# A change to a kernel

A Trainium2 kernel in raw Bass. Each change is traced through the code before it is run; then its result is given, and at the end why.

## The inputs

From the reference program:

~~~python
D_MODEL = 1024
BATCH = 1
SEQ = 512
DEPTH = 1
N_META = 16
BLOCK = 128
PAD = BLOCK - N_META
CHUNK = 64
HG_HEADS = D_MODEL // 128
HG_DK = 128
HG_DV = 128
HG_KDIM = HG_HEADS * HG_DK
HG_WIDTH = HG_HEADS * HG_DV
DA_HEADS = D_MODEL // 128
DA_D = 64
DA_WIDTH = DA_HEADS * 2 * DA_D
ROPE_DIM = DA_D // 4
ROPE_THETA = 500000.0
EPS = 1e-6
PROJ_SIZES = (HG_KDIM, HG_KDIM, HG_WIDTH, HG_WIDTH,
              DA_WIDTH, DA_WIDTH, DA_WIDTH, DA_WIDTH, D_MODEL, D_MODEL)
PROJ_WIDTH = sum(PROJ_SIZES)
kernel_name = "hgrn2_diffattn_gated_hybrid"
_drawn_inputs = setup_inputs
def setup_inputs(seed: int = 0) -> dict:
    key = jax.random.key(seed)
    ks = jax.random.split(key, 14)
    f32 = jnp.float32
    nrm = lambda k, shape, s: jax.random.normal(k, shape, f32) * s
    return {
        "x": nrm(ks[0], (BATCH, SEQ, D_MODEL), 1.0),
        "meta_tokens": nrm(ks[1], (N_META, D_MODEL), 1.0),
        "norm_g": 1.0 + nrm(ks[2], (DEPTH, D_MODEL), 0.02),
        "w_in": nrm(ks[3], (DEPTH, D_MODEL, PROJ_WIDTH), D_MODEL ** -0.5),
        "hg_lb_logits": nrm(ks[4], (DEPTH + 1, HG_KDIM), 0.5),
        "hg_norm_g": 1.0 + nrm(ks[5], (DEPTH, HG_DV), 0.02),
        "da_lambda": nrm(ks[6], (DEPTH, 4, DA_D), 0.1),
        "da_norm_g": 1.0 + nrm(ks[7], (DEPTH, 2 * DA_D), 0.02),
        "w_branch_a": nrm(ks[8], (DEPTH, HG_WIDTH, D_MODEL), HG_WIDTH ** -0.5),
        "w_branch_b": nrm(ks[9], (DEPTH, DA_WIDTH, D_MODEL), DA_WIDTH ** -0.5),
        "w_out": nrm(ks[10], (DEPTH, D_MODEL, D_MODEL), D_MODEL ** -0.5),
        "final_g": 1.0 + nrm(ks[11], (D_MODEL,), 0.02),
    }
def setup_inputs(seed=0):
    import zlib
    import numpy as np
    out = dict(_drawn_inputs(seed))
    spreads = {}
    factors = {'norm_g': 3.44, 'hg_norm_g': 8.0, 'da_norm_g': 8.0, 'final_g': 2.827}
    for name, (base, spread) in spreads.items():
        noise = np.random.default_rng([zlib.crc32(name.encode()), seed]).standard_normal(out[name].shape)
        drawn = base * np.exp(spread * noise) if base else spread * noise
        out[name] = __import__('jax').numpy.asarray(drawn.astype(out[name].dtype))
    for name, factor in factors.items():
        out[name] = (out[name] * factor).astype(out[name].dtype)
    return out
~~~

## The kernel

This version passes the check below. Parts that the changes do not touch are left out, as marked.

~~~python
from dataclasses import dataclass
import numpy as np
import concourse.bass as bass
from concourse import mybir
F32 = mybir.dt.float32
F32R = mybir.dt.float32r
BF16 = mybir.dt.bfloat16
U8 = mybir.dt.uint8
ALU = mybir.AluOpType
ACT = mybir.ActivationFunctionType
AX = mybir.AxisListType
P = 128
D = 1024
SEQ = 512
META = 16
TOK = META + SEQ
KT = D // P
HEADS = D // P
CH = SEQ // P
NT = CH + 1
EPS = 1e-6
LAM_INIT = 0.2
DA_D = 64
SCALE = DA_D ** -0.5
ROPE_DIM = DA_D // 4
ROPE_THETA = 500000.0
NEG = -1e30
# ... lines 28 to 34 stand in the diff
SLOTS = 7
UNIT_SLOTS = 4
SLOT_OF = (0, 2, 3, 1)
SETS = 2
UNITS = 4
PARTS = 7
PAIRS = ((HI, HZ), (AV, AZ), (HF, HQ), (AK, AQ))
PAIRS_A_HEAD = len(PAIRS)
PART_ORDER = (0, 1, 4, 5, 3, 6, 2)
T_ORDER = (1, 5, 2, 4)
BY_VECTOR = (0, 1, 5, 6)
BY_DMA = (3, 2, 4)
FIRST = 2 * UNITS
UNITS_END = FIRST + 2 * UNITS
GATES = KT - 2
HEAD_PAIRS = PAIRS_A_HEAD * HEADS - 2
ALL_PAIRS = HEAD_PAIRS + GATES
B0 = UNITS_END + PARTS * ALL_PAIRS + 1
OPENED = 2 * UNITS
LOWS_OPENED = UNITS + 1
ORDER = [(d, 0) for d in range(4)] + [(d, 1) for d in range(4)] + [(d, j) for d in range(4, KT) for j in range(2)]
BRANCH_UNITS = len(ORDER)
ALL_UNITS = BRANCH_UNITS + 8
Y_BANKS = ((1, 0, 2, 3), (4, 5, 6, 7))
OUT_BANKS = ((1, 4, 0, 5), (2, 6, 3, 7))
SLOTS_FIRST = 8 * UNITS + 4 * PARTS - 2
SLOTS_A_HEAD = 2 * PARTS * PAIRS_A_HEAD
HG_STEPS = ["l1", "l2", "l4", "l8", "l16", "l32", "l64", "keys", "values", "sums", "out", "turn"]
AT_STEPS = ["s0", "s1", "values", "t0", "s2", "a0", "t1", "a1", "t2", "s3", "a2", "t3", "a3", "turn"]
HG, AT = len(HG_STEPS), len(AT_STEPS)
FIRST_HG_AT = dict(zip(HG_STEPS, (2, 6, 10, 14, 17, 20, 23, 27, 29, 31, 35, 51)))
FIRST_AT_AT = dict(zip(AT_STEPS, (16, 16, 28, 31, 32, 34, 34, 36, 37, 40, 43, 48, 50, 57)))
HG_AT = dict(zip(HG_STEPS, (2, 7, 11, 14, 18, 22, 25, 28, 30, 33, 35, 52)))
AT_AT = dict(zip(AT_STEPS, (27, 27, 28, 33, 33, 35, 35, 37, 37, 39, 42, 46, 48, 55)))
@dataclass(frozen=True)
class Pair:
    q: object
    set: int
    loads: object
    gate: int = 0
    fours: object = 0
    adds: object = 0
def pair_of(h, p):
    q, loads = PAIRS_A_HEAD * h - 2 + p, 2 * h + 2 + p // 2
    if p % PAIRS_A_HEAD == PAIRS_A_HEAD - 1:
        return Pair(q, p % 2, loads, 0, h + 1 + p // PAIRS_A_HEAD)
    return Pair(q, p % 2, loads, 0, 0, (PAIRS_A_HEAD - 1) * h + p - 1)
def gate_pair(n):
    return Pair(HEAD_PAIRS + n, n % 2, 2 * HEADS + 2 + n // 2, n, HEADS + n + 1)
def constants():
    ident = np.eye(P, dtype=np.float32)
    q, k = np.arange(P)[:, None], np.arange(P)[None, :]
    bias = np.zeros((P, SEQ), np.float32)
    bias[:, SEQ - P:] = np.where(k <= q, np.float32(0), np.float32(NEG))
# ... lines 89 to 104 left out
    return {"c_ident": ident, "c_bias": bias, "c_masks": masks, "c_rope": rope}
def build(nc, x, meta_tokens, norm_g, w_in, lb_logits, hg_norm_g, da_lambda, da_norm_g,
# ... lines 107 to 141 left out
    ident, o = at("ident", [P, P], F32, o)
# ... lines 143 to 173 left out
    rows_in, o2 = at("rows_in", [2 * HEADS + 2, P], F32, o2)
# ... lines 175 to 189 left out
    lbt = cols(2 * HEADS + 2)
    f_mul, f_neg, f_add, e_0, e_1, e_m = (cols(HEADS) for _ in range(6))
# ... lines 192 to 195 left out
    ps = nc.alloc_psum_tensor("ps", [P, 8, 512], F32)
    def bank(i):
        return ps[:, i, :]
# ... lines 199 to 203 left out
    ident_in, norm_in, meta_in, rows_ready, tables_in = (sem(n) for n in (
        "ident_in", "norm_in", "meta_in", "rows_ready", "tables_in"))
# ... lines 206 to 210 left out
    hi_ready, lo_ready, w_used = sem("hi_ready"), sem("lo_ready"), sem("w_used")
# ... lines 212 to 229 left out
    v_pre, a_pre, g_pre, pe_pre = sem("v_pre"), sem("a_pre"), sem("g_pre"), sem("pe_pre")
    x_half = sem("x_half")
    u_ready_hi, u_ready_lo = sem("u_ready_hi"), sem("u_ready_lo")
    x_squared, x_ms, x_rstd, x_normed, x_turned = (sem(n) for n in (
        "x_squared", "x_ms", "x_rstd", "x_normed", "x_turned"))
# ... lines 235 to 249 left out
    def used(pr, j):
        return UNITS_END + PARTS * pr.q + PART_ORDER.index(j) + 1 + (PARTS if j == 4 else 0)
    def blk(a, i):
        return a[:, i // 2, i % 2 * BLK:(i % 2 + 1) * BLK]
    def part_at(a, j):
        return blk(a, PART_ORDER.index(j))
# ... lines 256 to 274 left out
    def unit_hi(act, r, loads, slot, free, negate=False):
        act.wait_ge(w_loaded[r], 16 * loads)
        if free is not None:
            act.wait_ge(w_used, free)
        act.activation(w_hi[:, slot, :], raw_at(r), ACT.Copy).then_inc(hi_ready, 1)
        if negate:
            act.activation(w_lo[:, slot, :], raw_at(r), ACT.Copy, scale=-1.0).then_inc(unit_neg, 1)
    def unit_lo(eng, n, r, slot, ready):
        eng.wait_ge(hi_ready, n)
        eng.tensor_tensor(w_lo[:, slot, :], raw_at(r), w_hi[:, slot, :].bitcast(F32), ALU.subtract).then_inc(ready, 1)
    def part_hi(act, pr, *js):
        for j in js:
            if j == 5:
                act.wait_ge(sum2_made, pr.q + 1)
            elif j == 6:
                act.wait_ge(sum4_made, pr.q + 1)
            elif j == 1:
                act.wait_ge(s1_added[pr.set], sets_done(pr))
            elif j == 2:
                act.wait_ge(s3_added[pr.set], sets_done(pr))
            elif j == 4:
# ... lines 296 to 327 left out
    def hg(h, step):
        return HG * (h + 1) + HG_STEPS.index(step) + 1
    def atn(h, step):
        return AT * (h + 1) + AT_STEPS.index(step) + 1
# ... lines 332 to 342 left out
    with block:
        @block.sync
        def _(sp):
# ... lines 346 to 379 left out
            for i in range(CH):
# ... lines 381 to 383 left out
                elif i == 1:
                    columns(0, HF, 0)
            columns(0, HQ, 1)
            sp.dma_start(rows_in[0:2 * HEADS, :], lb_logits.rearrange("r (h p) -> (r h) p", p=P)) \
                .then_inc(rows_ready, 16)
            sp.dma_start(rows_in[2 * HEADS:2 * HEADS + 1, :], hg_norm_g).then_inc(rows_ready, 16)
            sp.dma_start(rows_in[2 * HEADS + 1:2 * HEADS + 2, :], da_norm_g).then_inc(rows_ready, 16)
# ... lines 391 to 398 left out
            sp.wait_ge(lo_ready, 1)
            columns(0, HI, 0)
            sp.wait_ge(lo_ready, 2)
            columns(0, HZ, 1)
            sp.wait_ge(lo_ready, 3)
            columns(0, AV, 2)
            sp.wait_ge(lo_ready, 4)
            columns(0, AZ, 3)
            sp.wait_ge(lo_ready, LOWS_OPENED)
# ... lines 408 to 414 left out
            with sp.Fori(0, HEADS - 2) as i:
                loads_of_head(i + 1, False)
            loads_of_head(HEADS - 1, True)
            for n in range(GATES):
                before = gate_pair(n - 2) if n >= 2 else pair_of(HEADS - 1, n + 2)
# ... lines 420 to 422 left out
            for u, (d, j) in enumerate(ORDER):
# ... lines 424 to 429 left out
                else:
                    sp.wait_ge(lo_ready, LOWS_OPENED + u - 3)
                load(u % 4, (w_branch_a, w_branch_b)[j][d:d + 1, :, :])
            for half in range(2):
                for c in range(4):
                    u = BRANCH_UNITS + 4 * half + c
                    sp.wait_ge(lo_ready, LOWS_OPENED + u - 3)
# ... lines 437 to 446 left out
        def _(pool):
# ... lines 448 to 451 left out
            for n, i in enumerate(X_ORDER):
# ... lines 453 to 482 left out
                for pr, after, ahead in ((p_0, p_1_, p_2), (p_1_, p_2, p_3)):
                    add_part(pr, 4)
                    add_part(after, 3)
                    add_s3(ahead)
                    add_part(after, 2)
                    add_s1(ahead)
                second_half_of(h)
            def second_half_of(h):
                p_2, p_3, p_4, p_5 = (pair_of(h, 2), pair_of(h, 3), pair_of(h + 1, 0), pair_of(h + 1, 1))
                add_part(p_2, 4)
                rstd_pow(2 * h + 1)
                add_s3(p_4)
                add_part(p_3, 3)
                add_s1(p_4)
                add_part(p_3, 2)
                rstd_pow(2 * h + 2)
                add_part(p_4, 3)
                add_s3(p_5)
                add_part(p_4, 2)
                add_s1(p_5)
            add_unit(0, 1, 1)
            add_unit(1, 2, 2)
            add_unit(2, 3, 3)
            p_2, p_3 = pair_of(0, 2), pair_of(0, 3)
            add_s3(p_2)
            add_s1(p_2)
            add_part(p_2, 3)
            add_s3(p_3)
            add_part(p_2, 2)
            add_s1(p_3)
            second_half_of(0)
            with pool.Fori(0, HEADS - 1) as i:
                head(i + 1)
            for n in range(2, GATES):
                add_s3(gate_pair(n))
                add_s1(gate_pair(n))
            for j in BY_DMA:
                pool.wait_ge(part_added[j], 16 * (3 * HEADS - 2 if j == 4 else HEAD_PAIRS + 1))
            for r in range(SETS):
                pool.wait_ge(s3_added[r], sets_done(gate_pair(GATES - SETS + r)))
                pool.wait_ge(s1_added[r], sets_done(gate_pair(GATES - SETS + r)))
            pool.drain()
            for t in range(CH):
                pool.wait_ge(o_ms, t + 1)
                pool.tensor_tensor(rstd[:, t:t + 1], ms[:, t:t + 1], half_neg[:, 0:1], ALU.pow).then_inc(o_rstd, 1)
        @block.tensor
        def _(pe):
            def three(dst, w, rhs, start, stop):
                pe.matmul(dst, w[0], rhs[0], start=start, stop=False, skip_group_check=True)
                pe.matmul(dst, w[0], rhs[1], start=False, stop=False, skip_group_check=True)
                return pe.matmul(dst, w[1], rhs[0], start=False, stop=stop, skip_group_check=True)
            def turn_x(n):
                i = X_ORDER[n]
                if n == 0:
# ... lines 537 to 546 stand in the diff
                                         ident[0:META, 0:META])
                    else:
                        if (n, k) == (0, KT // 2):
                            pe.wait_ge(x_normed, 1)
                        t = pe.transpose(bank(4 + 2 * (i % 2) + k // 4)[:, (k % 4) * P:(k % 4 + 1) * P],
                                         x_in[:, i, k * P:(k + 1) * P], ident[:, :])
                t.then_inc(x_turned, 1)
            def recurrent_out(s, b):
                if s == 1:
                    t = bank(2)[:, b * HALF:(b + 1) * HALF]
                else:
                    t = ps[:, b, b * META:META + HALF]
                return t.rearrange("p (c t) -> p c t", t=P) if b else t
            def recurrent_in(s, b, k):
                if b:
                    return tuple(backwards(a, k) for a in (uT_hi, uT_lo))
                return tuple(a[:, k, META if s == 1 else 0:META + HALF] for a in (uT_hi, uT_lo))
            def section(s, slot, ks):
                for k in ks:
                    w = tuple(a[:, slot, k * P:(k + 1) * P] for a in (w_hi, w_lo))
                    if s in (0, 1, 4):
                        for b in range(2):
                            last = three(recurrent_out(s, b), w, recurrent_in(s, b, k), k == 0 and (s, b) != (1, 1),
                                         k == KT - 1)
                    elif s % 2 == 0:
                        for b in range(2):
                            rhs = tuple(a[:, k, b * (TOK // 2):(b + 1) * (TOK // 2)] for a in (uT_hi, uT_lo))
                            last = three(PAIR[:, b, :], w, rhs, k == 0, k == KT - 1)
                    else:
                        rhs = tuple(a[:, k, META:TOK] for a in (uT_hi, uT_lo))
                        last = three(bank(2), w, rhs, k == 0, k == KT - 1)
                    if k % 4 == 3:
                        last.then_inc(w_used, 1)
            def unit(j, k):
                if k == 0:
                    if j == 0:
                        pe.wait_ge(lo_ready, LOWS_OPENED)
                        pe.wait_ge(sec_taken, UNITS - 1)
                    else:
                        pe.wait_ge(unit_added[j - 1], 16)
                    if j == 1:
                        pe.wait_ge(sec_taken, UNITS)
                    elif j == 2:
                        pe.wait_ge(sec_taken, UNITS + 1)
                    elif j == 3:
                        pe.wait_ge(gate_ready, 3)
                section(4 + j, j, [k])
            def part(pr, j, half, meta):
                from_ = 0 if meta else META
                if half == 0:
                    pe.wait_ge(*low_done(pr, j))
                    if j == 0 and not (isinstance(pr.q, int) and pr.q == 0):
                        pe.wait_ge(c11_taken, pr.q)
                    elif j == 1 and not (isinstance(pr.q, int) and pr.q == 0):
                        pe.wait_ge(c12_out, pr.q)
                    elif j == 5:
                        pe.wait_ge(seeded, pr.q + 1)
                    elif j == 2:
                        pe.wait_ge(p50_saved, pr.q + 1)
                    elif j == 6:
                        pe.wait_ge(p1_saved, pr.q + 1)
                    elif j == 4:
                        pe.wait_ge(c22_out, pr.q + 1)
                for k in (2 * half, 2 * half + 1):
                    if j in (0, 3):
                        dst = bank(0)[:, from_:META + HALF]
                        rhs = tuple(a[:, (0 if j == 0 else KT // 2) + k, from_:META + HALF] for a in (uT_hi, uT_lo))
                    elif j == 6:
                        dst = bank(2)[:, 0:HALF]
                        rhs = tuple(a[:, KT // 2 + k, META + HALF:TOK] for a in (uT_hi, uT_lo))
                    else:
                        dst = bank(2)[:, 0:HALF] if j == 1 else chain_of(pr)
                        rhs = tuple(a[:, T_ORDER.index(j), k, :] for a in (t_hi, t_lo))
                    w = tuple(part_at(a, j)[:, k * P:(k + 1) * P] for a in (w_hi, w_lo))
                    last = three(dst, w, rhs, j in (0, 1) and k == 0, k == KT // 2 - 1)
                if half == 1:
                    last.then_inc(w_used, skipped(pr, j) + 1)
            def skipped(pr, j):
                if isinstance(pr.q, int) and (pr.q, j) == (0, 1):
                    return 1
                return 0
            def first_pairs(step):
                steps = [(pair_of(0, 2), j) for j in PART_ORDER if j != 4]
                steps += [(pair_of(0, 2) if j == 4 else pair_of(0, 3), j) for j in PART_ORDER]
                pr, j = steps[step // 2]
                if step == 0:
                    pe.wait_ge(sec_taken, UNITS + 2)
                elif step == 2:
                    pe.wait_ge(gate_ready, 4)
                if pr.q == 0 and step % 2 == 0 and j in T_ORDER:
                    pe.wait_ge(t_ready, T_ORDER.index(j) + 1)
                part(pr, j, step % 2, True)
            def half_section(s, half):
                pe.wait_ge(lo_ready, s + 1)
                pe.wait_ge(u_ready_lo, (3, NT)[half])
                for k in range(KT):
                    last = three(recurrent_out(s, half), tuple(a[:, s + 3 & 3, k * P:(k + 1) * P] for a in (w_hi, w_lo)),
                                 recurrent_in(s, half, k), k == 0, k == KT - 1)
                    if half == 1 and k % 4 == 3:
                        last.then_inc(w_used, 1)
# ... lines 647 to 660 stand in the diff
                pe.wait_ge(lo_ready, s + 1)
                pe.wait_ge(sec_taken, s - 1)
                section(s, s + 3 & 3, range(KT))
            def level(h, e):
                dst = bank(level_bank(e))
                if e == 1:
                    pe.wait_ge(k_ready, h + 1)
                    pe.wait_ge(og_ready, 2 * h + 1)
                    for c in range(CH):
                        mm = pe.matmul(ps[:, B_S + c // 2, (c % 2) * 192:(c % 2 + 1) * 192],
                                       kk[:, META + c * P:META + (c + 1) * P], q_1[:, c, :], start=True, stop=True)
                    mm.then_inc(hg_done, 1)
                    return
                pe.wait_ge(lvl_ready, 7 * h + e - 1)
                if e > 3:
                    pe.wait_ge(lvl_taken, 7 * h + e - 2)
                elif e == 3:
                    pe.wait_ge(og_ready, 2 * h + 2)
                if e == 7:
                    if isinstance(h, int) and h == 0:
                        pe.wait_ge(sec_taken, UNITS + 1)
                    else:
                        pe.wait_ge(c11_taken, pair_of(h, 0).q + 1)
                    pe.transpose(dst[0:META, 256:256 + P], vT_a[:, 0:META], ident[:, :])
                m = LEVELS[e - 1]
                for i in range(CH // 2):
                    mm = pe.matmul(walk(dst, i * P // 2, (P, 2), (m, P // (2 * m)), (1, m)),
                                   k_mix[:, i, :],
                                   walk(qq[:, i * P:], m, (HALF - m, 2), (2 * m, P // (2 * m)), (1, m)),
                                   start=True, stop=True)
                mm.then_inc(hg_done, 1)
            def keys_token_major(h):
                pe.wait_ge(lvl_ready, 7 * h + 7)
                pe.wait_ge(lvl_taken, 7 * h + 7)
                for c in range(CH - 1):
                    pe.transpose(bank(B_A)[:, c * P:(c + 1) * P],
                                 kk[:, META + c * P:META + (c + 1) * P], ident[:, :])
                pe.transpose(bank(B_A)[0:META, (CH - 1) * P:], kk[:, 0:META], ident[:, :]).then_inc(hg_done, 1)
            def values_token_major(vT, b, done):
                for c in range(CH):
                    mm = pe.transpose(bank(b)[:, c * P:(c + 1) * P],
                                      vT[:, META + c * P:META + (c + 1) * P], ident[:, :])
                mm.then_inc(done, 1)
            def state_sums(h):
                pe.wait_ge(va_ready, h + 1)
                g = bank(B_A)
                for c in range(CH - 1):
                    pe.matmul(g[:, (c + 1) * P:(c + 2) * P], k_tok[:, c, :], v_a[:, c, :], start=True, stop=True)
                pe.matmul(g[:, 0:P], k_tok[:, CH - 1, :], v_a[:, CH, :], start=True, stop=True) \
                    .then_inc(hg_done, 1)
            def outputs(h):
                pe.wait_ge(st_ready, h + 1)
                if not (isinstance(h, int) and h == 0):
                    pe.wait_ge(c21_taken, pair_of(h, 1).q + 1)
# ... lines 715 to 719 left out
            def turn(h, branch, b, done):
# ... lines 721 to 723 left out
                for c in range(CH):
                    dst = bank(b)[:, c * P:(c + 1) * P]
                    mm = pe.transpose(dst[:, ::-1] if branch == 0 and c >= CH // 2 else dst, on[:, c, :], ident[:, :])
                mm.then_inc(done, 1)
            def scores(h, b):
# ... lines 729 to 731 left out
                elif b > 1:
# ... lines 733 to 754 left out
            def turn_probs(h, b):
                pe.wait_ge(p_ready, 4 * h + b + 1)
                p = e1[:, b % 2, :]
                if b == 0:
                    pe.wait_ge(vb_ready, h + 1)
                    pe.transpose(bank(B_T)[0:META, 256:256 + P], vT_b[:, 0:META], ident[:, :])
                else:
                    pe.wait_ge(pT_ready, 4 * h + b)
                for j in range(b + 1):
                    pe.transpose(bank(B_T)[:, j * P:(j + 1) * P], p[:, META + j * P:META + (j + 1) * P],
                                 ident[:, :])
                dst = bank(B_T if b < CH - 1 else B_A)[0:META, 3 * P:]
                pe.transpose(dst, p[:, 0:META], ident[:, :]).then_inc(at_done, 1)
# ... lines 768 to 832 left out
            with pe.Fori(0, HEADS - 2) as i:
                head(i + 1, False)
            head(HEADS - 1, True)
            for n in range(GATES):
                if n == 0:
                    pe.wait_ge(og_ready, 2 * HEADS + 1)
                    pe.wait_ge(nb_ready, 4 * HEADS)
                for j in PART_ORDER:
                    for half in range(2):
                        if j != 4:
                            part(gate_pair(n), j, half, False)
                        elif n > 0:
                            part(gate_pair(n - 1), j, half, False)
                        else:
                            part(pair_of(HEADS - 1, PAIRS_A_HEAD - 1), j, half, False)
            branches = (oa_hi, oa_lo), (ob_hi, ob_lo)
            pe.wait_ge(oalo_ready, 4)
            for u, (d, j) in enumerate(ORDER):
                if u == 0:
                    pe.wait_ge(c21_taken, ALL_PAIRS - 1)
                elif u == 1:
                    pe.wait_ge(c11_taken, ALL_PAIRS)
                elif u == 2:
                    pe.wait_ge(c12_out, ALL_PAIRS)
                elif u == 3:
                    pe.wait_ge(c21_taken, ALL_PAIRS)
                elif (d, j) == (0, 1):
# ... lines 860 to 862 left out
                pe.wait_ge(lo_ready, LOWS_OPENED + u + 1)
# ... lines 864 to 868 left out
                    for half in range(2):
                        part(gate_pair(GATES - 1), 4, half, False)
            pe.wait_ge(y_taken, 2 * KT - 4)
            def project(j, c, t):
                for k in range(2):
                    mt = tuple(a[:, 2 * c + k, t * P:(t + 1) * P] for a in (m_hi, m_lo))
                    ws = tuple(a[:, SLOT_OF[c], 512 * k:512 * (k + 1)] for a in (w_hi, w_lo))
                    last = three(bank(OUT_BANKS[j][t]), mt, ws, c == 0 and k == 0, c == 3 and k == 1)
                return last
            for c in range(4):
                pe.wait_ge(lo_ready, LOWS_OPENED + BRANCH_UNITS + c + 1)
                pe.wait_ge(mlo_ready, 2 * c + 2)
                for t in range(CH):
                    last = project(0, c, t)
                    if c == 3 and t < CH - 1:
                        last.then_inc(o_done, 1)
                last.then_inc(w_used, 2)
            pe.wait_ge(y_taken, 2 * KT)
            for t in range(CH):
                for c in range(4):
                    if t == 0:
                        pe.wait_ge(lo_ready, LOWS_OPENED + BRANCH_UNITS + 4 + c + 1)
                    last = project(1, c, t)
                last.then_inc(o_done, 1)
        @block.scalar
        def _(act):
            act.dma_start(ident[:, :], c_ident).then_inc(ident_in, 16)
            act.dma_start(x_in[0:META, CH, :], meta_tokens).then_inc(meta_in, 16)
            act.wait_ge(g_pre, 1)
            act.activation(warm, half_neg, ACT.Square)
            act.sem_inc(og_ready, 2)
            act.sem_inc(hg_done, HG)
            act.sem_inc(at_done, AT)
            act.sem_inc(gate_ready, 2)
            def square_x(n):
                i = X_ORDER[n]
                m = P if i < CH else META
                act.wait_ge(*((x_loaded[i], 16) if i < CH else (meta_in, 16)))
                if n > 0:
                    act.wait_ge(x_squared, n)
                act.activation(x_sq[0:m, :], x_in[0:m, i, :], ACT.Square, accum_out=ss[0:m, i:i + 1]) \
                    .then_inc(x_squared, 1)
            def turned_x(n):
                i = X_ORDER[n]
                act.wait_ge(x_turned, n + 1)
                if i == CH:
                    act.activation(uT_hi[:, :, 0:META], bank(3)[:, 0:KT * META].rearrange("p (k t) -> p k t", k=KT),
                                   ACT.Copy).then_inc(u_ready_hi, 1)
                    return
                for g in range(2):
                    ins = act.activation(uT_hi[:, 4 * g:4 * g + 4, META + i * P:META + (i + 1) * P],
                                         bank(4 + 2 * (i % 2) + g).rearrange("p (k t) -> p k t", k=4), ACT.Copy)
                ins.then_inc(u_ready_hi, 1)
            square_x(0)
# ... lines 923 to 937 stand in the diff
            act.activation(e_0, e_0, ACT.Exp).then_inc(a_pre, 1)
            act.activation(e_1, e_1, ACT.Exp).then_inc(a_pre, 1)
            pair = lambda t: t.rearrange("p (b t) -> p b t", b=2)
            def first_take(s):
                act.wait_ge(w_used, 2 * s + 2)
                if s == 0:
                    act.activation(kk[:, 0:META], ps[:, 0, 0:META], ACT.Tanh, scale=0.5)
                    act.activation(pair(kk[:, META:]), ps[:, 0:2, META:META + HALF], ACT.Tanh, scale=0.5) \
                        .then_inc(sec_taken, 1)
                    act.wait_ge(sec_taken, 1)
                    act.sem_inc(k_tanh, 1)
                elif s == 1:
                    act.activation(q_1[:, :, 0:P], bank(2).rearrange("p (c t) -> p c t", c=CH), ACT.Copy) \
                        .then_inc(sec_taken, 1)
                elif s == 2:
                    act.activation(pair(kT[:, :]), PAIR, ACT.Copy).then_inc(sec_taken, 1)
                else:
                    act.activation(qT[:, :], bank(2), ACT.Copy).then_inc(sec_taken, 1)
            def take_first(s):
                act.wait_ge(w_used, FIRST + 2 * (s - 4) + 2)
                if s == 4:
                    act.activation(vT_a[:, 0:META], ps[:, 0, 0:META], ACT.Copy)
                    act.activation(pair(vT_a[:, META:]), ps[:, 0:2, META:META + HALF], ACT.Copy).then_inc(sec_taken, 1)
                elif s == 6:
                    act.activation(pair(vT_b[:, :]), PAIR, ACT.Copy).then_inc(sec_taken, 1)
                else:
                    act.wait_ge(gate_ready, 2 if s == 5 else 3)
                    act.activation(th_z[:, :], bank(2), ACT.Tanh, scale=0.5).then_inc(th_ready, 1)
            def t_high(i, sum_, n):
                act.wait_ge(sum_, n)
                act.activation(t_hi[:, i, :, :], t_raw[:, i, :, :], ACT.Copy).then_inc(t_hi_ready, 1)
            act.wait_ge(g_pre, 5)
            unit_hi(act, 3, 1, 2, None)
            first_take(0)
            unit_hi(act, 0, 2, 0, 4)
            first_take(1)
            t_high(0, t1_sum, 3)
            first_take(2)
            unit_hi(act, 1, 2, 1, 6, True)
            t_high(1, t2_sum, 2)
            first_take(3)
            def save_p1(pr):
                act.wait_ge(w_used, used(pr, 1))
                act.wait_ge(c22_out, pr.q)
                act.activation(p_1[:, :], bank(2)[:, 0:HALF], ACT.Copy).then_inc(p1_saved, 1)
            def save_p50(pr):
                act.wait_ge(w_used, used(pr, 5))
                act.wait_ge(c12_out, pr.q)
                act.activation(p_50[:, :], chain_of(pr), ACT.Copy).then_inc(p50_saved, 1)
            def seed(pr, normed=None):
                act.wait_ge(w_used, used(pr, 0))
                if normed is not None:
                    act.wait_ge(on_ready, normed)
                if not (isinstance(pr.q, int) and pr.q < 2):
# ... lines 992 to 1044 left out
            def c_11(h, p, last):
# ... lines 1046 to 1051 left out
                elif p == 1:
                    act.wait_ge(at_done, atn(h - 1, "t0"))
                    act.activation(vT_b[:, 0:META + HALF], src, ACT.Copy).then_inc(c11_taken, 1)
                elif p == 2:
# ... lines 1056 to 1066 left out
            def c_21(h, p, last):
# ... lines 1068 to 1073 left out
                elif last:
                    gate_21(p - 2, pr)
                elif p == 2:
# ... lines 1077 to 1098 left out
            def first_head():
                p_2, p_3, p_4 = pair_of(0, 2), pair_of(0, 3), pair_of(1, 0)
                unit_hi(act, 2, 2, 2, FIRST, True)
                t_high(3, t4_sum, 2)
                unit_hi(act, 3, 2, 3, 2, True)
# ... lines 1104 to 1223 left out
            with act.Fori(0, HEADS - 2) as i:
                head(i + 1, False)
            head(HEADS - 1, True)
            def branch_hi(u):
# ... lines 1228 to 1233 left out
                unit_hi(act, raw, loads, SLOT_OF[raw], free)
# ... lines 1235 to 1237 left out
            for n in range(GATES):
                pr = gate_pair(n)
                before = gate_pair(n - 1) if n > 0 else pair_of(HEADS - 1, 3)
# ... lines 1241 to 1259 left out
                if more:
                    part_hi(act, more, 3)
                    if n < 4:
                        act.wait_ge(og_ready, 2 * HEADS + 2)
# ... lines 1264 to 1284 left out
                if j + t > 0:
                    act.wait_ge(o_sq, CH * j + t)
                act.activation(y_sq[:, :], y_out[:, t, 512 * j:512 * (j + 1)], ACT.Square,
                               accum_out=(ss, ss2)[j][:, t:t + 1]).then_inc(o_sq, 1)
            def finish_left(t):
                act.wait_ge(o_gained, t + 1)
                act.wait_ge(o_rstd, t + 1)
                act.activation(y_out[:, t, 0:512], y_out[:, t, 0:512], ACT.Copy, scale=rstd[:, t:t + 1]) \
                    .then_inc(y_left, 1)
                act.wait_ge(y_left, t + 1)
                act.dma_start(out[t * P:(t + 1) * P, 0:512], y_out[:, t, 0:512]).then_inc(left_stored, 16)
            for t in range(CH):
                square_out(0, t)
            for t in range(CH):
                square_out(1, t)
                finish_left(t)
        @block.vector
        def _(dve):
            own = [0]
            def pre(ins):
                own[0] += 1
                ins.then_inc(v_pre, 1)
                return own[0]
            def norm_x(n):
                i = X_ORDER[n]
                m = P if i < CH else META
                dve.wait_ge(x_rstd, n + 1)
                if n == 0:
                    dve.wait_ge(norm_in, 16)
                    for half, ready in enumerate((x_half, x_normed)):
                        part = x_in[:, i, 512 * half:512 * (half + 1)]
                        dve.scalar_tensor_tensor(part, part, rstd[:, i:i + 1], g_in[:, 512 * half:512 * (half + 1)],
                                                 ALU.mult, ALU.mult).then_inc(ready, 1)
                    return
                dve.scalar_tensor_tensor(x_in[0:m, i, :], x_in[0:m, i, :], rstd[0:m, i:i + 1], g_in[0:m, :],
                                         ALU.mult, ALU.mult).then_inc(x_normed, 1)
            def mean_x(n):
                i = X_ORDER[n]
                m = P if i < CH else META
                dve.wait_ge(x_squared, n + 1)
                dve.tensor_scalar(ms[0:m, i:i + 1], ss[0:m, i:i + 1], 1.0 / D, EPS, ALU.mult, ALU.add) \
                    .then_inc(x_ms, 1)
            def turned_x(n):
                i = X_ORDER[n]
                dve.wait_ge(u_ready_hi, n + 1)
                if i == CH:
                    dve.tensor_tensor(uT_lo[:, :, 0:META], bank(3)[:, 0:KT * META].rearrange("p (k t) -> p k t", k=KT),
                                      uT_hi[:, :, 0:META].bitcast(F32), ALU.subtract).then_inc(u_ready_lo, 1)
                    return
                for g in range(2):
                    lo, hi = (a[:, 4 * g:4 * g + 4, META + i * P:META + (i + 1) * P] for a in (uT_lo, uT_hi))
                    ins = dve.tensor_tensor(lo, bank(4 + 2 * (i % 2) + g).rearrange("p (k t) -> p k t", k=4),
                                            hi.bitcast(F32), ALU.subtract)
                ins.then_inc(u_ready_lo, 1)
# ... lines 1339 to 1360 stand in the diff
            dve.wait_ge(v_pre, 2)
            pre(dve.tensor_reduce(lam2, lam_pr[:, :, :], AX.X, ALU.add))
            pre(dve.tensor_tensor(e_m, lbt[:, 0:HEADS], lbt[:, HEADS:2 * HEADS], ALU.max))
            dve.wait_ge(v_pre, 4)
            pre(dve.tensor_tensor(e_0, lbt[:, 0:HEADS], e_m, ALU.subtract))
# ... lines 1366 to 1371 stand in the diff
            pre(dve.tensor_scalar(neg_lam, neg_lam, LAM_INIT, None, ALU.subtract))
            dve.wait_ge(g_pre, 5)
            dve.wait_ge(a_pre, 3)
            n = pre(dve.tensor_tensor(e_1, e_0, e_1, ALU.add))
            dve.wait_ge(v_pre, n)
            n = pre(dve.reciprocal(e_m, e_1))
            dve.wait_ge(v_pre, n)
            n = pre(dve.tensor_tensor(e_1, e_0, e_m, ALU.mult))
            dve.wait_ge(v_pre, n)
            pre(dve.tensor_scalar(f_mul, e_1, -0.5, 0.5, ALU.mult, ALU.add))
            n = pre(dve.tensor_scalar(f_neg, e_1, 0.5, -0.5, ALU.mult, ALU.add))
            dve.wait_ge(v_pre, n)
            n = pre(dve.tensor_tensor(f_add, e_1, f_mul, ALU.add))
            dve.wait_ge(v_pre, n)
            unit_lo(dve, 4, 3, 2, lo_ready)
            half_1, half_2 = slice(META, META + HALF), slice(META + HALF, TOK)
            k_1, k_2 = slice(0, KT // 2), slice(KT // 2, KT)
            dve.wait_ge(u_ready_lo, NT)
            t1, t2, t3, t4 = (t_raw[:, i, :, :] for i in range(4))
            dve.tensor_tensor(t1, uT_hi[:, k_1, half_1].bitcast(F32), uT_hi[:, k_1, half_2].bitcast(F32),
                              ALU.subtract).then_inc(t1_sum, 1)
            dve.wait_ge(t1_sum, 1)
            dve.tensor_tensor(t1, t1, uT_lo[:, k_1, half_1].bitcast(F32), ALU.add).then_inc(t1_sum, 1)
            dve.wait_ge(t1_sum, 2)
            dve.tensor_tensor(t1, t1, uT_lo[:, k_1, half_2].bitcast(F32), ALU.subtract).then_inc(t1_sum, 1)
            unit_lo(dve, 5, 0, 0, lo_ready)
            t_of, at_ = {1: f[:, META:]}, 0
            for m in (2, 4, 8, 16, 32, 64, 128):
                t_of[m] = tt[:, at_:at_ + SEQ // m]
                at_ += SEQ // m
            to_end = tt[:, TOK - META:TOK]
            OWN = 60
            def opening(h, mark, chain):
                if isinstance(h, int) and h == 0:
                    dve.wait_ge(k_tanh, 1)
                    dve.wait_ge(sec_taken, 2)
                    dve.tensor_scalar(f[:, :], kk[:, :], f_mul[:, 0:1], f_add[:, 0:1], ALU.mult, ALU.add)
                    chain(dve.tensor_scalar(kk[:, :], kk[:, :], f_neg[:, 0:1], f_mul[:, 0:1], ALU.mult, ALU.add))
                else:
                    dve.wait_ge(f_ready, h)
                    dve.wait_ge(c21_taken, pair_of(h - 1, 2).q + 1)
                    dve.wait_ge(c22_out, pair_of(h - 1, 2).q + 1)
                dve.wait_ge(hg_done, hg(h - 1, "out"))
                odd = walk(q_1[:, 0, :], 1, (2 * (P + P // 2) - 1, 2), (P + P // 2, 2), (2, P // 2))
                dve.tensor_tensor(q_1[:, :, P:].rearrange("p (r i) t -> p r i t", r=2), odd,
                                  walk(f[:, META:], 1, (HALF - 1, 2), (P, 2), (2, P // 2)), ALU.mult).then_inc(k_ready, 1)
                mark(dve.tensor_tensor_scan(to_end[:, META - 2::-1], f[:, META - 1:0:-1], f[:, META - 1:0:-1], 1.0,
                                            ALU.mult, ALU.bypass))
                mark(dve.tensor_tensor(qq[:, :].rearrange("p (c t) -> p c t", c=CH), q_1[:, :, 0:P],
                                       f[:, META:].rearrange("p (c t) -> p c t", c=CH), ALU.mult))
            first = [0]
            def first_mark(ins):
                first[0] += 1
                ins.then_inc(dve_own, 1)
# ... lines 1426 to 1470 left out
            def head(h, last):
# ... lines 1472 to 1480 left out
                def c_22(p, before=False):
# ... lines 1482 to 1485 left out
                    elif last:
                        dst = gates_at(p - 2)[1][:, HALF:]
                    elif p == 2:
# ... lines 1489 to 1494 left out
                def c_12(p):
# ... lines 1496 to 1499 left out
                    elif p == 1:
                        dve.wait_ge(at_done, atn(h - 1, "t0"))
                        dst = vT_b[:, META + HALF:]
                    elif last:
                        dst = gates_at(p - 2)[0][:, HALF:]
                    elif p == 2:
# ... lines 1506 to 1510 left out
                    elif p == 3:
# ... lines 1512 to 1520 left out
                def next_level(m, taken=None):
                    chained()
                    if m > 1:
                        dve.wait_ge(lvl_ready, 7 * h + LEVELS.index(m))
# ... lines 1525 to 1539 left out
                    if m == 1:
                        chain(dve.tensor_tensor(
                            aa[:, :, :].rearrange("p (r i) t -> p r i t", r=2), first_products[:, :, :, 0:P],
                            walk(ident[:, :], 0, (0, 2), (0, 2), (1, P)), ALU.mult))
                    if m > 1 and taken != 0:
                        dve.wait_ge(lvl_taken, 7 * h + LEVELS.index(m))
# ... lines 1546 to 1633 left out
                def states():
                    dve.wait_ge(hg_done, hg(h, "sums"))
                    chain(dve.tensor_copy(st[:, 0, :], bank(B_A)[:, 0:P]))
                    for c in range(CH - 1):
                        ins = dve.scalar_tensor_tensor(st[:, c + 1, :], st[:, c, :], t_of[128][:, c:c + 1],
# ... lines 1639 to 1801 left out
            with dve.Fori(0, HEADS - 2) as i:
                head(i + 1, False)
            head(HEADS - 1, True)
            def branch_lo(u):
                unit_lo(dve, OPENED + u + 1, u % 4, SLOT_OF[u % 4], lo_ready)
# ... lines 1807 to 1812 left out
            for n in range(GATES):
                pr = gate_pair(n)
                before = gate_pair(n - 1) if n > 0 else pair_of(HEADS - 1, 3)
# ... lines 1816 to 1840 left out
            def merge(d):
# ... lines 1842 to 1844 left out
                for b in range(2):
                    if b == 1:
                        dve.wait_ge(w_used, B0 + 2 * ORDER.index((d, 1)) + 2)
                    else:
                        dve.wait_ge(w_used, B0 + 2 * ORDER.index((d, 0)) + 2)
# ... lines 1850 to 1915 left out
~~~

## The check

Each version is built for the chip and then run in the instruction-level simulator with its race detector on. The run must end, and the outputs must be finite and agree with the reference within bounds. A version can fail by a data race, a semaphore race, a deadlock, NaN or inf, wrong values, a read of memory that it has not written, or a refusal by the build. The simulator fills memory that was never written with NaN and refuses most reads of bytes that still belong to an earlier tile.

## Change 1, to the kernel above

~~~diff
--- before.py
+++ after.py
@@ -28,7 +28,7 @@
 HUGE = 3e38
 LEVELS = [1 << i for i in range(7)]
 SCRATCH = 4096
-X_ORDER = (0, 1, CH, 2, 3)
+X_ORDER = (0, CH, 1, 2, 3)
 HQ, HF, HI, HZ, AQ, AK, AV, AZ, GA, GB = (i * D for i in range(10))
 UNIT = 1024
 BLK = 512
@@ -537,10 +537,8 @@
                     pe.wait_ge(x_half, 1)
                 else:
                     pe.wait_ge(x_normed, n + 1)
-                if i == CH:
-                    pe.wait_ge(v_pre, 1)
-                elif n > 2:
-                    pe.wait_ge(u_ready_lo, n - 2)
+                if i in (2, 3):
+                    pe.wait_ge(u_ready_lo, X_ORDER.index(i - 2) + 1)
                 for k in range(KT):
                     if i == CH:
                         t = pe.transpose(bank(3)[:, k * META:(k + 1) * META], x_in[0:META, CH, k * P:(k + 1) * P],
@@ -647,14 +645,15 @@
             pe.wait_ge(ident_in, 16)
             turn_x(0)
             turn_x(1)
+            turn_x(2)
             pe.wait_ge(rows_ready, 48)
-            pe.transpose(bank(3)[:, 256:256 + 2 * HEADS + 2], rows_in[:, :], ident[0:2 * HEADS + 2, 0:2 * HEADS + 2]) \
+            pe.transpose(bank(1)[:, 0:2 * HEADS + 2], rows_in[:, :], ident[0:2 * HEADS + 2, 0:2 * HEADS + 2]) \
                 .then_inc(pe_pre, 1)
-            turn_x(2)
+            half_section(0, 0)
             turn_x(3)
-            half_section(0, 0)
             turn_x(4)
             half_section(1, 0)
+            pe.wait_ge(v_pre, 1)
             half_section(0, 1)
             half_section(1, 1)
             for s in range(2, UNITS):
@@ -923,15 +922,15 @@
             square_x(1)
             square_x(2)
             turned_x(0)
+            unit_hi(act, 0, 1, 3, None)
+            turned_x(1)
             square_x(3)
-            turned_x(1)
-            unit_hi(act, 0, 1, 3, None)
             turned_x(2)
             square_x(4)
+            unit_hi(act, 1, 1, 0, None)
+            unit_hi(act, 2, 1, 1, None)
             turned_x(3)
-            unit_hi(act, 1, 1, 0, None)
             turned_x(4)
-            unit_hi(act, 2, 1, 1, None)
             act.wait_ge(v_pre, 3)
             act.activation(lam2, lam2, ACT.Exp).then_inc(a_pre, 1)
             act.wait_ge(v_pre, 6)
@@ -1339,22 +1338,20 @@
             mean_x(0)
             norm_x(0)
             mean_x(1)
+            mean_x(2)
             norm_x(1)
-            mean_x(2)
+            norm_x(2)
             turned_x(0)
+            unit_lo(dve, 1, 0, 3, lo_ready)
+            turned_x(1)
             mean_x(3)
-            norm_x(2)
-            norm_x(3)
-            dve.wait_ge(pe_pre, 1)
-            pre(dve.tensor_copy(lbt, bank(3)[:, 256:256 + 2 * HEADS + 2]))
-            turned_x(1)
-            unit_lo(dve, 1, 0, 3, lo_ready)
             turned_x(2)
             mean_x(4)
+            norm_x(3)
             norm_x(4)
-            turned_x(3)
+            dve.wait_ge(pe_pre, 1)
+            pre(dve.tensor_copy(lbt, bank(1)[:, 0:2 * HEADS + 2]))
             unit_lo(dve, 2, 1, 0, lo_ready)
-            turned_x(4)
             unit_lo(dve, 3, 2, 1, lo_ready)
             dve.wait_ge(tables_in, 64)
             pre(dve.tensor_tensor(lam_pr[:, :, :], lam_in[:, 0:4:2, :], lam_in[:, 1:4:2, :], ALU.mult))
@@ -1366,6 +1363,8 @@
             pre(dve.tensor_tensor(e_1, lbt[:, HEADS:2 * HEADS], e_m, ALU.subtract))
             pre(dve.tensor_scalar(gain_a, lbt[:, 2 * HEADS:2 * HEADS + 1], 0.5, None, ALU.mult))
             pre(dve.tensor_scalar(gain_b, lbt[:, 2 * HEADS + 1:2 * HEADS + 2], 0.5 * (1.0 - LAM_INIT), None, ALU.mult))
+            turned_x(3)
+            turned_x(4)
             dve.wait_ge(a_pre, 1)
             n = pre(dve.tensor_tensor(neg_lam, lam2[:, 1:2], lam2[:, 0:1], ALU.subtract))
             dve.wait_ge(v_pre, n)
~~~

### Trace

1. Inventory, in diff order.
   - `X_ORDER` becomes (0, 4, 1, 2, 3), with meta at n=1.
   - `turn_x`: the `v_pre` wait for meta goes. Tiles 2 and 3 wait `u_ready_lo` at `X_ORDER.index(i - 2) + 1`.
   - PE opening: three turns, the rows transpose into bank 1 columns 0:18, `half_section(0, 0)`, two turns, `half_section(1, 0)`, then `v_pre >= 1`.
   - ACT: `unit_hi` and `square_x` calls move around `turned_x`.
   - DVE: `mean_x`, `norm_x`, `turned_x`, `unit_lo` and the `lbt` copy are reordered. The copy reads bank 1.
   - DVE: `turned_x(3)` and `turned_x(4)` move after the `gain_b` instruction.

2. Does each turn wait for its own normalised tile?
   - `norm_x` runs n=0, 1, 2, 3, 4 on DVE, and each increments `x_normed` once. For n=0 the second half does it, and the first half raises `x_half`.
   - `turn_x(1)` waits for 2 (meta), `turn_x(2)` for 3 (tile 1), `turn_x(3)` for 4 and `turn_x(4)` for 5.
   - All match.

3. Are the turn banks safe to overwrite?
   - `bank(4 + 2 * (i % 2) + k // 4)` gives tile 0 banks 4 and 5, tile 1 banks 6 and 7, tile 2 banks 4 and 5, tile 3 banks 6 and 7.
   - Tile 2 waits `u_ready_lo >= 0+1 = 1`, raised by `turned_x(0)` on DVE. That follows `u_ready_hi >= 1`, so ACT has also read.
   - Tile 3 waits `X_ORDER.index(1) + 1 = 3`. The increments come for n=0, 1, 2, and n=2 is tile 1.
   - Both reuses are covered, readers on both engines included.

4. Is removing the meta turn's `v_pre` wait safe?
   - Bank 3 columns 0:128 are now written first, in `turn_x(1)`. The rows transpose no longer touches bank 3.
   - ACT reads bank 3 after `x_turned >= 2`, and DVE after `u_ready_hi >= 2`.
   - No printed PE write enters bank 3 between those reads. Later sections follow `half_section(*, 1)`, which waits `u_ready_lo >= NT = 5`.
   - The removed wait protected a sharing that no longer exists.

5. Bank 1 now holds the row statistics.
   - The transpose takes `rows_in` [18,128] to `bank(1)[:, 0:18]` on 128 partitions, fp32, after `rows_ready >= 48` (three DMAs of 16, the full total).
   - DVE reads it after `pe_pre >= 1`.
   - Does a PE write meet that read? `recurrent_out(0, 0)` is `ps[:, 0, 0:272]`, bank 0. `recurrent_out(1, 0)` is bank 2 columns 0:256. Turns use 4 to 7.
   - The first write to bank 1 is `half_section(0, 1)` at `ps[:, 1, 16:272]`, behind `pe.wait_ge(v_pre, 1)`. The first `pre` on DVE is exactly the `lbt` copy.
   - Neither bytes nor bank collide.

6. Do accumulation bits suffer?
   - The Trainium skill's PSUM page says a first matmul clears the bits of the whole bank on written quadrants, while data stays.
   - `half_section(0, 1)` starts at k=0 with `start=True`, after the rows transpose is finished and copied.
   - Bank 2: `half_section(1, 0)` completes all eight k before `half_section(1, 1)` clears bits, so a finished sum only keeps its data.
   - `half_section(0, 0)` also finishes its group before anything else enters bank 0.

7. Inputs of `half_section(0, 0)`.
   - It reads uT columns 0:272: meta, tile 0 and tile 1, which are n=1, 0, 2.
   - `(3, NT)[half]` gives `u_ready_lo >= 3`, all three.
   - The weight slot is `(0 + 3) & 3 = 3`, filled by `unit_hi(act, 0, 1, 3, None)` and `unit_lo(dve, 1, 0, 3, lo_ready)`; `lo_ready >= 1` covers both.
   - For s=1 the slot is 0 and `lo_ready >= 2` comes from `unit_lo(dve, 2, 1, 0, lo_ready)`. For s=2 it is slot 1, `lo_ready >= 3`. `hi_ready` counts 1, 2, 3 still follow raw 0, 1, 2.

8. Can the opening deadlock?
   - ACT: squares 0, 1, 2 need loads. `turned_x(0)` needs PE turn 0, which needs DVE `norm_x(0)`.
   - DVE: `mean_x(1)` and `mean_x(2)` need squares 2 and 3 (counts), both issued by ACT before `turned_x(0)`. `norm_x(1)` and `norm_x(2)` need `x_rstd` 2 and 3, whose means have been issued.
   - DVE `turned_x(0)`, `unit_lo` 1 and `turned_x(1)` need ACT's `turned_x(0)`, `unit_hi` and `turned_x(1)`, in ACT order.
   - DVE `mean_x(3)` needs square 3, which ACT issues after `turned_x(1)`. ACT `turned_x(2)` needs only PE turn 2. DVE `turned_x(2)` then raises `u_ready_lo` to 3.
   - `mean_x(4)` needs square 4, which waits on `x_squared >= 4` and its load, not on DVE. Then `norm_x(3)` and `norm_x(4)` raise `x_normed` to 5.
   - PE, after the rows transpose and `half_section(0, 0)`, turns n=3 and n=4. No wait returns to DVE's later work.

9. The late DVE turns.
   - `pe_pre` is raised before PE enters `half_section(0, 0)`. `unit_lo` 2 and 3 need ACT's second and third units, placed before ACT's `turned_x(3)`.
   - Then `v_pre` runs: copy 1, `lam_pr` 2, `lam2` 3, `e_m` 4, `e_0` 5, `e_1` 6, gains 7 and 8. `turned_x(3)` and `turned_x(4)` wait `u_ready_hi` 4 and 5.
   - ACT reaches its `v_pre >= 3` only after `turned_x(4)`, which needs PE turn 4, already free by step 8. DVE's `a_pre >= 1` stands after both turns. No cycle.
   - PE's `v_pre >= 1` is met even before `lo_ready >= 2` on the same DVE queue.

10. Same-engine dependencies.
    - `lbt` is copied at `v_pre` 1 and first read after `dve.wait_ge(v_pre, 2)`. `lam_pr` is covered by that wait too.
    - `e_0` and `e_1` follow `v_pre >= 4`. `neg_lam` still waits for ACT's `lam2`.
    - `x_sq` reuse keeps `act.wait_ge(x_squared, n)`.
    - The half differences read uT after `dve.wait_ge(u_ready_lo, NT)`.

11. Does earlier weight work overlay live data?
    - `unit_lo` 2 and 3 now may run before PE has turned tiles 2 and 3, so `w_lo` slots 0 and 1 must not share bytes with `x_in`. The layout lines are left out.
    - `kk`, a possible overlay, is written only after `w_used >= 2`, past every turn.

12. Unseen producers.
    - The pool body of the `X_ORDER` loop and the loads of raw 2, raw 3 and the tables are left out. DVE now needs `tables_in >= 64` and raw 2 before its last two turns, so a load gated on `u_ready_lo` 5 would hang. The printed lines show no such gate; the later SP waits are on `lo_ready`, which reaches 3 before those turns.

13. Weighing.
    - The riskiest new access is the row statistics in bank 1, closed by `pe.wait_ge(v_pre, 1)` before `half_section(0, 1)`. Next is tile 3 into banks 6 and 7, closed by the count 3.
    - Remaining risk sits in the unseen layout and load gates. The forecast is a pass.

Verdict before the run: it passes the check (chance of passing: 88 in 100).

### Result

The version passed the check. It also gave the right result on a Trainium2 chip.

## Why change 1 passed

A near version failed with a data race:

~~~text
PsumBankConflict: PSUM bank conflict (core 0): PE WRITE(ps) and the earlier Activation READ(ps) both use PSUM bank 3, partitions 0-31, and nothing orders them: the earlier instruction is Activation instruction #10 and engine PE is only synchronized with Activation instructions through #6.
Prior Instruction I-3807 : ACT Activation wait:S[x_turned]>=2 out=[dt.float32r@uT_hi_49_set:[[4224, 128], [528, 8], [1, 16]]] in=[dt.float32@ps_set+1536:[[4096, 128], [1, 128]], 0, 1, 0] func=ActivationFunctionType.Copy  update:S[u_ready_hi]++1
[cut]
~~~

From that version to this one:

~~~diff
--- before.py
+++ after.py
@@ -648,5 +648,5 @@
             turn_x(2)
             pe.wait_ge(rows_ready, 48)
-            pe.transpose(bank(3)[:, 256:256 + 2 * HEADS + 2], rows_in[:, :], ident[0:2 * HEADS + 2, 0:2 * HEADS + 2]) \
+            pe.transpose(bank(1)[:, 0:2 * HEADS + 2], rows_in[:, :], ident[0:2 * HEADS + 2, 0:2 * HEADS + 2]) \
                 .then_inc(pe_pre, 1)
             half_section(0, 0)
@@ -654,4 +654,5 @@
             turn_x(4)
             half_section(1, 0)
+            pe.wait_ge(v_pre, 1)
             half_section(0, 1)
             half_section(1, 1)
@@ -1350,5 +1351,5 @@
             norm_x(4)
             dve.wait_ge(pe_pre, 1)
-            pre(dve.tensor_copy(lbt, bank(3)[:, 256:256 + 2 * HEADS + 2]))
+            pre(dve.tensor_copy(lbt, bank(1)[:, 0:2 * HEADS + 2]))
             unit_lo(dve, 2, 1, 0, lo_ready)
             unit_lo(dve, 3, 2, 1, lo_ready)
~~~

The change makes meta tile n=1, so `turn_x(1)` writes bank 3 before the rows transpose. ACT then reads columns 0:128 of that bank on `x_turned >= 2`.

The near version still sent the rows transpose to `bank(3)[:, 256:256 + 2 * HEADS + 2]`. Its columns are disjoint from ACT's, but it is the same bank. The message names the pair: a PE write against an Activation read at `ps_set+1536` (3 × 512, bank 3), with PE ordered only through Activation instruction #6 and the read being #10. The PSUM skill page gives the same rule: guard by bank and quadrant, not by address.

The original kernel put the rows transpose ahead of the meta turn, whose `x_turned` ACT awaits, and held that turn behind `v_pre >= 1`.

Here the transpose goes to `bank(1)[:, 0:2 * HEADS + 2]`, which no earlier printed PE write or read uses. Its reader is the `lbt` copy, the first `pre`. The next writer, `half_section(0, 1)`, stands behind `pe.wait_ge(v_pre, 1)`. The same order also follows from its `u_ready_lo >= NT`: DVE's `turned_x(4)` comes after `dve.wait_ge(v_pre, 4)`. The version with the transpose in bank 1 but without the explicit wait was not run.

The trace in hindsight. The forecast was right. Steps 4 and 5 decided it: the meta turn alone keeps bank 3, and the row statistics have bank 1 until the `lbt` copy is done. Step 3's counts hold on recount: tile 2 waits for 1, tile 3 for 3. So do step 9's eight `pre` increments up to `gain_b`.

Step 11 rested on the left-out layout and step 12 on left-out loads and the pool body. The simulator pass settles those for the simulated build: no overlay race and no load gate that hangs. The separate chip run gave the right result.

To carry over. When a reorder of PE work moves one PSUM user ahead of another in the same bank, list every reader of that bank on ACT and DVE and find the wait that puts each before the next PE write, even where the columns are disjoint.
